# A change to a kernel

A Trainium2 kernel in Tile for eight cores. Each change is traced through the code before it is run; then its result is given, and at the end why.

## The inputs

From the reference program:

~~~python
D_MODEL = 1024
BATCH = 1
SEQ = 1024
DEPTH = 1
CHUNK = 64
PLE_DIM = 256
MIX_WIDTH = D_MODEL // 2
N_BRANCH = 3
A_HEAD_DIM = 64
A_HEADS = MIX_WIDTH // A_HEAD_DIM
A_LEFT_CHUNKS = 8
A_BAND = (A_LEFT_CHUNKS + 1) * CHUNK
REL_CLIP = 128
B_KERNEL = 31
C_HEAD_DIM = 128
C_HEADS = MIX_WIDTH // C_HEAD_DIM
C_CONV = 4
D_FF = 4 * D_MODEL
ALPHA = (2 * DEPTH) ** 0.25
BETA = (8 * DEPTH) ** -0.25
LN_EPS = 1e-5
RMS_EPS = 1e-6
NEG_INF = -1e30
IN_SIZES = ([MIX_WIDTH] * 3
            + [2 * MIX_WIDTH]
            + [MIX_WIDTH] * 4
            + [C_HEADS] * 2
            + [D_MODEL] * N_BRANCH)
IN_WIDTH = sum(IN_SIZES)
kernel_name = "hybrid_streaming_encoder_block"
_first_inputs = setup_float32
_narrow_inputs = setup_float32
~~~

The reference program's inputs, by name, type and shape, before any split over the cores:

~~~text
x: bfloat16 [1, 1024, 1024]
p: bfloat16 [1, 1, 1024, 256]
w_in: bfloat16 [1, 1024, 7688]
rel_bias: bfloat16 [1, 8, 257]
conv_w: bfloat16 [1, 31, 512]
conv_bias: bfloat16 [1, 512]
conv_ln_g: bfloat16 [1, 512]
conv_ln_b: bfloat16 [1, 512]
dn_conv_w: bfloat16 [1, 4, 1536]
dn_a_log: bfloat16 [1, 4]
dn_dt_bias: bfloat16 [1, 4]
dn_norm_g: bfloat16 [1, 128]
w_branch: bfloat16 [1, 3, 512, 1024]
w_out: bfloat16 [1, 1024, 1024]
ln1_g: bfloat16 [1, 1024]
ln1_b: bfloat16 [1, 1024]
w_up: bfloat16 [1, 1024, 4096]
w_down: bfloat16 [1, 4096, 1024]
w_pe_gate: bfloat16 [1, 1024, 1024]
w_pe_proj: bfloat16 [1, 256, 1024]
ln2_g: bfloat16 [1, 1024]
ln2_b: bfloat16 [1, 1024]
~~~

## The kernel

This version passes the check below.

~~~python
from contextlib import ExitStack
import ml_dtypes
import numpy as np
import concourse.bass as bass
from concourse import mybir
from concourse.alu_op_type import AluOpType as OP
BF = mybir.dt.bfloat16
F32 = mybir.dt.float32
AF = mybir.ActivationFunctionType
D = 1024
NT = 8
ALPHA = 2.0 ** 0.25
LN_EPS = 1e-5
RMS_EPS = 1e-6
G8 = [list(range(8))]
OFF_QA, OFF_KA, OFF_VA, OFF_UB = 0, 512, 1024, 1536
OFF_QC, OFF_KC, OFF_VC, OFF_ZC, OFF_BA, OFF_G = 2560, 3072, 3584, 4096, 4608, 4616
CORES = ("core_a", "core_b", "hbm")
def input_shard_spec():
    return {
        "p": (None, None, CORES, None),
        "rel_bias": (None, CORES, None),
        "conv_w": (None, None, CORES),
        "conv_bias": (None, CORES),
        "dn_a_log": (None, ("core_a", "core_b")),
        "dn_dt_bias": (None, ("core_a", "core_b")),
    }
def _consts():
    j = np.arange(128)[:, None]
    i = np.arange(128)[None, :]
    def level(b):
        return (j // (2 * b) == i // (2 * b)) & ((j // b) % 2 == 0) & ((i // b) % 2 == 1)
    blocks = [(j == i), (j < i), (j <= i), level(1)] + [level(1 << l).T for l in range(7)] + [j + i == 127]
    return np.concatenate(blocks, axis=1).astype(ml_dtypes.bfloat16)
def kernel(tc, ins, outs):
    nc = tc.nc
    x, w_in = ins["x"], ins["w_in"]
    pid = nc.sync.partition_id()
    pid_v = nc.vector.partition_id()
    head = nc.sync.snap(pid // 2)
    head_v = nc.vector.snap(pid_v // 2)
    cst = nc.inline_tensor(_consts(), name="cst")
    NCST = 12
    NW = 6
    with (
        tc.sbuf_pool(name="keep", bufs=1) as kp,
        tc.sbuf_pool(name="wt", bufs=1) as wt,
        tc.sbuf_pool(name="tmp", bufs=2) as tp,
        tc.psum_pool(name="ps", bufs=1) as ps,
        tc.tile_pool(name="dr", bufs=1, space=bass.MemoryType.DRAM) as dr,
    ):
        def pc(shape=(128, 512), dt=F32):
            return ps.tile(list(shape), dt, tag="c", name="pc", bufs=3)
        def pab(shape=(128, 512), dt=F32):
            return ps.tile(list(shape), dt, tag="ab", name="pab", bufs=2)
        def pf(shape=(128, 512), dt=F32):
            return ps.tile(list(shape), dt, tag="f", name="pf", bufs=2)
        def pg(shape=(128, 512), dt=F32):
            return ps.tile(list(shape), dt, tag="g", name="pg", bufs=1)
        dma = nc.sync.dma_start
        MUL, ADD, SUB, MAX, MIN = OP.mult, OP.add, OP.subtract, OP.max, OP.min
        V, S, P, T = nc.vector, nc.scalar, nc.gpsimd, nc.tensor
        def keep(shape, dt=BF, name=None, tag=None):
            return kp.tile(list(shape), dt, name=name, tag=tag or name)
        rA, rB, rC = [keep([128, 8, 64], BF, "r" + nm) for nm in "ABC"]
        stack = ExitStack()
        cc = stack.enter_context(tc.collective(replica_groups=G8, shared_outs=[rA[:], rB[:], rC[:]], sems=3))
        def exchange(i, r, src):
            inc = cc.remote_dma_broadcast_einops(r[:], src[:], remote_sem=cc.sems[i], rearrange="R P S F -> S P R F")
            cc.wait_inc(cc.sems[i], inc, acquire=[r[:]])
        cm = keep([128, NCST * 128], BF, "cm")
        dma(out=cm[:, 0:128], in_=cst[:, 0:128])
        ident = cm[:, 0:128]
        xs = wt.tile([128, NT, D], BF, tag="s0", name="xs")
        xv = x[0].rearrange("(t p) d -> p t d", p=128)
        def wload(dst, off, n, dyn=None):
            src = w_in[0][:, bass.ds(off + dyn, n)] if dyn is not None else w_in[0][:, off:off + n]
            dma(out=dst, in_=src.rearrange("(k p) c -> p k c", p=128))
        wC = keep([128, 8, 384], BF, "wC")
        wV = keep([128, 8, 72], BF, "wV")
        wA = keep([128, 8, 128], BF, "wA")
        wB = keep([128, 8, 128], BF, "wB")
        for t in range(6):
            dma(out=xs[:, t, :], in_=xv[:, t, :])
        wload(wV[:, :, 64:72], OFF_BA, 8)
        wload(wV[:, :, 0:64], OFF_VA, 64, pid * 64)
        for t in range(6, NT):
            dma(out=xs[:, t, :], in_=xv[:, t, :])
        wload(wC[:, :, 128:256], OFF_KC, 128, head * 128)
        dma(out=cm[:, 128:], in_=cst[:, 128:])
        wload(wC[:, :, 256:320], OFF_VC, 64, pid * 64)
        wload(wC[:, :, 0:128], OFF_QC, 128, head * 128)
        wload(wA[:, :, 0:64], OFF_QA, 64, pid * 64)
        wload(wA[:, :, 64:128], OFF_KA, 64, pid * 64)
        wload(wB[:, :, 0:64], OFF_UB, 64, pid * 64)
        wload(wB[:, :, 64:128], OFF_UB + 512, 64, pid * 64)
        pdma = P.dma_start
        dcf = keep([4, 1536], BF, "dcf", tag="egr")
        pdma(dcf[:], ins["dn_conv_w"][0])
        ab2 = keep([128, 2], BF, "ab2")
        pdma(ab2[:, 0:1], ins["dn_a_log"].broadcast_to([128, 1]))
        pdma(ab2[:, 1:2], ins["dn_dt_bias"].broadcast_to([128, 1]))
        rbv = keep([1, 257], BF, "rbv")
        pdma(rbv[:], ins["rel_bias"][0])
        cwn = keep([32, 128], BF, "cwn")
        cbias = keep([128, 64], BF, "cbias")
        pdma(cwn[0:31, 0:64], ins["conv_w"][0])
        pdma(cwn[0:31, 64:128], ins["conv_w"][0])
        pdma(cbias[:], ins["conv_bias"].broadcast_to([128, 64]))
        dcw = keep([4, 384], BF, "dcw")
        V.tensor_copy(out=dcw[:, 128:256], in_=dcf[:, bass.ds(head_v * 128 + 512, 128)])
        V.tensor_copy(out=dcw[:, 0:128], in_=dcf[:, bass.ds(head_v * 128, 128)])
        V.tensor_copy(out=dcw[:, 256:320], in_=dcf[:, bass.ds(pid_v * 64 + 1024, 64)])
        V.tensor_copy(out=dcw[:, 320:384], in_=dcf[:, bass.ds(pid_v * 64 + 1024, 64)])
        ext = keep([1, 768], BF, "ext")
        V.tensor_copy(out=ext[:, 0:511], in_=rbv[:, 256:257].broadcast_to([1, 511]))
        V.tensor_copy(out=ext[:, 511:767], in_=rbv[:, 256:0:-1])
        V.memset(ext[:, 767:768], 0.0)
        extd = dr.tile([1, 768], BF, name="extd")
        pdma(extd[:], ext[:])
        biasM = keep([128, 640], BF, "biasM")
        ed = extd[:]
        toep = bass.AP(tensor=ed.tensor, offset=ed.offset, ap=[[1, 128], [1, 640]])
        biasR = keep([128, 640], BF, "biasR")
        pdma(biasR[:], toep)
        zw = keep([128, 512], BF, "zw", tag="kq")
        V.memset(zw[:], 0.0)
        for _ in range(6):
            wp_ = pf()
            T.matmul(wp_[:], lhsT=zw[:, 0:128], rhs=zw[:], start=True, stop=True)
        xT = wt.tile([128, 8, D], BF, tag="s1", name="xT")
        def xpose(t):
            pt = (pc, pab)[t % 2]([128, 8, 128], BF)
            for k in range(8):
                T.transpose(pt[:, k, :], xs[:, t, k * 128:(k + 1) * 128], ident)
            if t % 2 == 0:
                V.tensor_copy(out=xT[:, :, t * 128:(t + 1) * 128], in_=pt[:])
            else:
                S.copy(out=xT[:, :, t * 128:(t + 1) * 128], in_=pt[:])
        for t in range(4):
            xpose(t)
        dwp = pf([128, 3, 4], BF)
        for i in range(3):
            T.transpose(dwp[:, i, :], dcw[:, i * 128:(i + 1) * 128], ident[0:4, 0:4])
        dws = keep([128, 3, 4], F32, "dws")
        V.tensor_copy(out=dws[:], in_=dwp[:])
        dg = keep([128, 3, 4, 128], BF, "dg")
        for i in (1, 0, 2):
            for k in range(4):
                V.tensor_scalar(dg[:, i, k, :], ident, dws[:, i, k:k + 1], None, MUL)
        for t in range(4, NT):
            xpose(t)
        xTo = keep([128, 8, 128], BF, "xTo")
        V.tensor_copy(out=xTo[:], in_=xT[:, :, bass.ds(pid_v * 128, 128)])
        big = []
        def load(dst, src):
            sv = src.rearrange("(k p) c -> p k c", p=128)
            step = max(1, 1024 // src.shape[1])
            for c in range(0, src.shape[0] // 128, step):
                ins_ = dma(out=dst[:, c:c + step, :], in_=sv[:, c:c + step, :])
                if len(big) >= 4:
                    tc.add_manual_dep(ins_.ins, big[-4].ins.name,
                                      mybir.DependencyInfo(mybir.DependencyClass.Sync, mybir.DependencyReason.DATA),
                                      reason="few loads in flight")
                big.append(ins_)
        wg = []
        for g in range(3):
            t_ = wt.tile([128, 8, D], BF, tag="s%d" % (2 + g), name="wg")
            load(t_, w_in[0][:, OFF_G + g * D:OFF_G + (g + 1) * D])
            wg.append(t_)
        u1 = wt.tile([128, 8, D], BF, tag="s5", name="u1")
        wz = u1[:, 0:4, :].rearrange("p a b -> p (a b)").rearrange("p (k c) -> p k c", k=8)
        load(wz, w_in[0][:, OFF_ZC:OFF_ZC + 512])
        def bcast(name, n, row):
            t_ = keep([128, n], BF, name)
            dma(out=t_[:], in_=row.broadcast_to([128, n]))
            return t_
        pv = keep([128, 256], BF, "pv")
        dma(out=pv[:], in_=ins["p"][0][0])
        wpp = keep([128, 2, D], BF, "wpp")
        dma(out=wpp[:], in_=ins["w_pe_proj"][0].rearrange("(k p) c -> p k c", p=128))
        cg = bcast("cg", 512, ins["conv_ln_g"])
        cb = bcast("cb", 512, ins["conv_ln_b"])
        ng = bcast("ng", 128, ins["dn_norm_g"])
        g1 = bcast("g1", D, ins["ln1_g"])
        b1 = bcast("b1", D, ins["ln1_b"])
        load(u1[:, 4:8, :], ins["w_branch"][0][0])
        strict, incl, lvl0 = cm[:, 128:256], cm[:, 256:384], cm[:, 384:512]
        lvlT = [cm[:, (4 + i) * 128:(5 + i) * 128] for i in range(7)]
        tri32 = keep([128, 128], F32, "tri32")
        P.tensor_copy(out=tri32[:], in_=incl)
        ones32 = keep([128, 128], F32, "ones32")
        P.memset(ones32[:], 1.0)
        onesb = keep([128, 1], BF, "onesb")
        P.memset(onesb[:], 1.0)
        half = keep([128, 16], F32, "half")
        P.memset(half[:, 0:8], -0.5)
        P.memset(half[:, 8:16], 0.5)
        vA = keep([128, 8, 64], BF, "vA")
        ba = keep([128, 2, 8], F32, "ba")
        for h in range(2):
            pt = pf([128, 4, 72])
            for t4 in range(4):
                t = h * 4 + t4
                for k in range(8):
                    T.matmul(pt[:, t4, :], lhsT=xT[:, k, t * 128:(t + 1) * 128], rhs=wV[:, k, :],
                             start=k == 0, stop=k == 7)
            S.copy(out=vA[:, h * 4:h * 4 + 4, :], in_=pt[:, :, 0:64])
            V.tensor_copy(out=ba[:, 0, h * 4:h * 4 + 4].unsqueeze(2), in_=pt[:, :, bass.ds(head_v + 64, 1)])
            V.tensor_copy(out=ba[:, 1, h * 4:h * 4 + 4].unsqueeze(2), in_=pt[:, :, bass.ds(head_v + 68, 1)])
        cwp = pf([128, 32], BF)
        T.transpose(cwp[:, 0:31], cwn[0:31, :], ident[0:31, 0:31])
        wl = keep([128, 16], F32, "wl")
        P.memset(wl[:], 0.0)
        V.tensor_scalar(wl[0:64, 0:15], cwp[0:64, 30:0:-2], 0.5, None, MUL)
        V.tensor_scalar(wl[0:64, 15:16], cwp[0:64, 0:1], 0.5, None, MUL)
        V.tensor_scalar(wl[64:128, 0:15], cwp[64:128, 29:0:-2], 0.5, None, MUL)
        id2 = keep([128, 64], BF, "id2")
        P.tensor_tensor(id2[:], cm[:, 0:64], cm[:, 64:128], ADD)
        Wc = keep([128, 16, 64], BF, "Wc")
        P.tensor_tensor(Wc[:], id2[:].unsqueeze(1).broadcast_to([128, 16, 64]),
                        wl[:].unsqueeze(2).broadcast_to([128, 16, 64]), MUL)
        beta = keep([128, 8], F32, "beta")
        S.activation(beta[:], ba[:, 0, :], AF.Tanh, scale=0.5)
        V.tensor_scalar(beta[:], beta[:], 1.0, 0.5, ADD, MUL)
        abf = keep([128, 2], F32, "abf")
        V.tensor_copy(out=abf[:], in_=ab2[:])
        nA = keep([128, 1], F32, "nA")
        S.activation(nA[:], abf[:, 0:1], AF.Exp)
        az = keep([128, 8], F32, "az")
        ax = keep([128, 8], F32, "ax")
        V.tensor_scalar(az[:], ba[:, 1, :], abf[:, 1:2], None, ADD)
        V.tensor_scalar(ax[:], az[:], -1.0, None, MUL)
        V.tensor_tensor(ax[:], ax[:], az[:], MIN)
        S.activation(ax[:], ax[:], AF.Exp)
        S.activation(ax[:], ax[:], AF.Ln, bias=1.0)
        V.scalar_tensor_tensor(az[:], az[:], 0.0, ax[:], MAX, ADD)
        gg = keep([128, 8], F32, "gg")
        V.tensor_scalar(gg[:], az[:], nA[:], -1.0, MUL, MUL)
        gcp = pf([128, 16])
        T.matmul(gcp[:, 0:8], lhsT=tri32[:], rhs=gg[:], start=True, stop=True)
        T.matmul(gcp[:, 8:16], lhsT=ones32[:], rhs=gg[:], start=True, stop=True)
        gcs = keep([128, 16], F32, "gcs")
        V.tensor_copy(out=gcs[:], in_=gcp[:])
        gc, gl = gcs[:, 0:8], gcs[:, 8:16]
        egs = keep([128, 16], F32, "egs")
        S.activation(egs[:], gcs[:], AF.Exp)
        egc, egl = egs[:, 0:8], egs[:, 8:16]
        kd = keep([128, 8], F32, "kd")
        V.tensor_tensor(kd[:], gl, gc, SUB)
        S.activation(kd[:], kd[:], AF.Exp)
        def mb(m, n=4):
            return m.unsqueeze(1).broadcast_to([128, n, 128])
        mid = wt.tile([128, 8, 8, 128], BF, tag="s0", name="mid")
        NTm, Em = mid[:, 0:5], mid[:, 5]
        P.memset(NTm.rearrange("p a b c -> p (a b c)"), 0.0)
        top = keep([128, 1], F32, "top")
        P.memset(top[:], 0.0)
        P.memset(top[0:64, :], 1.0)
        kq = keep([128, 8, 2, 128], BF, "kq")
        vT = keep([128, D], BF, "vT")
        V.tensor_copy(out=wC[:, :, 320:384], in_=wC[:, :, 256:320])
        sq = keep([128, 2, 8, 128], BF, "sq")
        hc = {}
        for i, nm in ((1, "k"), (0, "q"), (2, "v")):
            h_ = keep([128, 4 + D], BF, "hc" + nm)
            P.memset(h_[:, 0:4], 0.0)
            hc[i] = h_
        def project(i, ptile, ev):
            h_ = hc[i]
            for hf in range(2):
                pt = ptile()
                for k in range(8):
                    T.matmul(pt[:], lhsT=wC[:, k, i * 128:(i + 1) * 128], rhs=xT[:, k, hf * 512:(hf + 1) * 512],
                             start=k == 0, stop=k == 7)
                ev(out=h_[:, 4 + hf * 512:4 + (hf + 1) * 512], in_=pt[:])
            for hf in range(2):
                pt = ptile()
                for k in range(4):
                    o = 1 + k + hf * 512
                    T.matmul(pt[:], lhsT=dg[:, i, k, :], rhs=h_[:, o:o + 512], start=k == 0, stop=k == 3)
                th = tp.tile([128, 512], BF, tag="th", name="th", bufs=2)
                S.activation(th[:], pt[:], AF.Tanh, scale=0.5)
                if i == 2:
                    dst = vT[:, hf * 512:(hf + 1) * 512]
                    V.scalar_tensor_tensor(dst, th[:], 1.0, pt[:], ADD, MUL)
                else:
                    dst = kq[:, hf * 4:hf * 4 + 4, 1 - i, :]
                    V.scalar_tensor_tensor(dst, th[:].rearrange("p (a b) -> p a b", a=4), 1.0,
                                           pt[:].rearrange("p (a b) -> p a b", a=4), ADD, MUL)
                    (V if i == 1 else P).tensor_tensor(sq[:, 1 - i, hf * 4:hf * 4 + 4, :], dst, dst, MUL)
        ss = keep([128, 16], F32, "ss")
        def norms(i):
            pss = pf([128, 8])
            for n in range(8):
                T.matmul(pss[:, n:n + 1], lhsT=sq[:, i, n, :], rhs=onesb[:], start=True, stop=True)
            V.tensor_scalar(ss[:, i * 8:i * 8 + 8], pss[:], 4 * RMS_EPS, None, ADD)
        project(1, pc, V.tensor_copy)
        E = keep([128, 8, 128], BF, "E")
        egr = keep([128, 8, 128], BF, "egr")
        for h in range(2):
            hs = slice(h * 4, h * 4 + 4)
            gcr = pf([128, 4, 128])
            for n in range(4):
                T.matmul(gcr[:, n, :], lhsT=gg[:, h * 4 + n:h * 4 + n + 1].broadcast_to([128, 128]), rhs=tri32[:],
                         start=True, stop=True)
            earg = tp.tile([128, 4, 128], F32, tag="sb", name="earg", bufs=2)
            for n in range(4):
                m = h * 4 + n
                if h == 0:
                    V.tensor_scalar(earg[:, n, :], gcr[:, n, :], gc[:, m:m + 1], 0.0, SUB, MIN)
                else:
                    S.activation(earg[:, n, :], gcr[:, n, :], AF.Relu, bias=gc[:, m:m + 1], scale=-1.0)
            S.activation(E[:, hs, :], earg[:], AF.Exp, scale=1.0 if h == 0 else -1.0)
            P.tensor_tensor(Em[:, hs, :], E[:, hs, :], mb(incl), MUL)
            S.activation(egr[:, hs, :], gcr[:], AF.Exp)
        norms(0)
        rkb = keep([128, 8], F32, "rkb")
        rs2 = keep([128, 8], F32, "rs2")
        V.reciprocal(rs2[:], ss[:, 0:8])
        V.tensor_tensor(rkb[:], beta[:], rs2[:], MUL)
        def blk(ap, b, odd):
            return ap.rearrange("p n (a t b) -> p n a t b", t=2, b=b)[:, :, :, odd, :]
        def premask(eng, l, h):
            hs = slice(h * 4, h * 4 + 4)
            eng.tensor_tensor(blk(NTm[:, l - 1, hs, :], 1 << l, 0), blk(NT_[:, hs, :], 1 << l, 0),
                              blk(mb(lvlT[l]), 1 << l, 0), MUL)
        N_ = keep([128, 8, 128], BF, "N_")
        NT_ = keep([128, 8, 128], BF, "NT_")
        X = keep([128, 8, 128], BF, "X", tag="hck")
        XT = keep([128, 8, 128], BF, "XT")
        for h in range(2):
            hs = slice(h * 4, h * 4 + 4)
            gp = pc([128, 4, 128])
            for n in range(4):
                T.matmul(gp[:, n, :], lhsT=kq[:, h * 4 + n, 0, :], rhs=kq[:, h * 4 + n, 0, :], start=True, stop=True)
            for n in range(4):
                m = h * 4 + n
                if h == 0:
                    V.scalar_tensor_tensor(N_[:, m, :], gp[:, n, :], rkb[:, m:m + 1], E[:, m, :], MUL, MUL)
                else:
                    S.mul(out=N_[:, m, :], in_=gp[:, n, :], mul=rkb[:, m:m + 1])
            if h == 1:
                V.tensor_tensor(N_[:, hs, :], N_[:, hs, :], E[:, hs, :], MUL)
        for h in range(2):
            hs = slice(h * 4, h * 4 + 4)
            tq = pc([128, 4, 128], BF)
            for n in range(4):
                T.transpose(tq[:, n, :], N_[:, h * 4 + n, :], ident)
            S.copy(out=NT_[:, hs, :], in_=tq[:])
            V.tensor_tensor(X[:, hs, :], N_[:, hs, :], mb(lvl0), MUL)
            V.tensor_tensor(X[:, hs, :], mb(ident), X[:, hs, :], SUB)
            premask(V, 1, h)
        for h in range(2):
            hs = slice(h * 4, h * 4 + 4)
            tq = pc([128, 4, 128], BF)
            for n in range(4):
                T.transpose(tq[:, n, :], X[:, h * 4 + n, :], ident)
            S.copy(out=XT[:, hs, :], in_=tq[:])
        for l in range(2, 6):
            for h in range(2):
                premask(V if l == 2 else P, l, h)
        for l in range(1, 7):
            b = 1 << l
            Ys = []
            for h in range(2):
                Y = tp.tile([128, 4, 128], BF, tag="Y%d" % h, name="Y", bufs=1)
                yp = pc([128, 4, 128])
                for n in range(4):
                    m = h * 4 + n
                    if l < 6:
                        T.matmul(yp[:, n, :], lhsT=NTm[:, l - 1, m, :], rhs=X[:, m, :], start=True, stop=True)
                    else:
                        T.matmul(yp[:, n, 64:128], lhsT=NT_[:, m, :], rhs=X[:, m, 64:128], start=True, stop=True)
                if l < 6:
                    S.copy(out=Y[:], in_=yp[:])
                else:
                    S.mul(out=Y[:, :, 64:128], in_=yp[:, :, 64:128], mul=top[:, 0:1])
                Ys.append(Y)
            for h in range(2):
                hs = slice(h * 4, h * 4 + 4)
                Y = Ys[h]
                zp = pc([128, 2, 4, 64])
                for n in range(4):
                    m = h * 4 + n
                    T.matmul(zp[:, 0, n, :], lhsT=XT[:, m, :], rhs=blk(Y[:, n:n + 1, :], b, 1)[:, 0], start=True, stop=True)
                if l < 6:
                    for n in range(4):
                        m = h * 4 + n
                        T.matmul(zp[:, 1, n, :], lhsT=Y[:, n, :], rhs=blk(XT[:, m:m + 1, :], b, 0)[:, 0], start=True, stop=True)
                xo = blk(X[:, hs, :], b, 1)
                V.tensor_tensor(xo, xo, zp[:, 0].rearrange("p n (a b) -> p n a b", b=b), SUB)
                if l < 6:
                    xe = blk(XT[:, hs, :], b, 0)
                    V.tensor_tensor(xe, xe, zp[:, 1].rearrange("p n (a b) -> p n a b", b=b), SUB)
        gbp = pg([128, 16])
        for k in range(8):
            T.matmul(gbp[:, k:k + 1], lhsT=g1[:, k * 128:(k + 1) * 128], rhs=ident[:, 0:1], start=True, stop=True)
            T.matmul(gbp[:, 8 + k:9 + k], lhsT=b1[:, k * 128:(k + 1) * 128], rhs=ident[:, 0:1], start=True, stop=True)
        gbT = keep([128, 16], F32, "gbT")
        V.tensor_copy(out=gbT[:], in_=gbp[:])
        for c, e in ((0, 512), (512, 640)):
            bp = pg([128, e - c])
            T.matmul(bp[:], lhsT=cm[:, 11 * 128:12 * 128], rhs=biasR[:, c:e], start=True, stop=True)
            S.copy(out=biasM[:, c:e], in_=bp[:])
        V.memset(biasM[0:64, 576:640], -1e30)
        V.memset(biasM[64:128, 0:64], -1e30)
        rk = keep([128, 8], F32, "rk")
        rki = keep([128, 8], F32, "rki")
        rq = keep([128, 8], F32, "rq")
        brk = keep([128, 8], F32, "brk")
        P.tensor_tensor(rk[:], rs2[:], half[:, 8:16], OP.pow)
        V.scalar_tensor_tensor(rki[:], ss[:, 0:8], 0.5, rk[:], MUL, MUL)
        V.tensor_tensor(kd[:], kd[:], rk[:], MUL)
        V.tensor_tensor(brk[:], beta[:], rk[:], MUL)
        AK = keep([128, 8, 2, 128], BF, "AK")
        rhs = keep([128, 8, 192], BF, "rhs")
        tkp = pf([128, 8, 128], BF)
        for n in range(8):
            T.transpose(tkp[:, n, :], kq[:, n, 0, :], ident)
        for n in range(8):
            S.mul(out=rhs[:, n, 64:192], in_=tkp[:, n, :], mul=egc[:, n:n + 1])
        V.tensor_tensor(AK[:, :, 1, :], tkp[:], kd[:].unsqueeze(2).broadcast_to([128, 8, 128]), MUL)
        project(2, pab, V.tensor_copy)
        tvp = pf([128, 8, 128], BF)
        for n in range(8):
            T.transpose(tvp[:, n, :], vT[:, n * 128:(n + 1) * 128], ident)
        V.tensor_tensor(rhs[:, :, 0:64], tvp[:, :, 0:64], rki[:].unsqueeze(2).broadcast_to([128, 8, 64]), MUL)
        project(0, pab, S.copy)
        for h in range(2):
            gp = pf([128, 4, 128])
            for n in range(4):
                T.matmul(gp[:, n, :], lhsT=kq[:, h * 4 + n, 0, :], rhs=kq[:, h * 4 + n, 1, :], start=True, stop=True)
            for n in range(4):
                m = h * 4 + n
                V.scalar_tensor_tensor(AK[:, m, 0, :], gp[:, n, :], rk[:, m:m + 1], Em[:, m, :], MUL, MUL)
        qt = egr
        P.tensor_tensor(qt[:], kq[:, :, 1, :], egr[:], MUL)
        norms(1)
        P.tensor_tensor(rq[:], ss[:, 8:16], half[:, 0:8], OP.pow)
        V.tensor_scalar(rq[:], rq[:], 128.0 ** -0.5, None, MUL)
        UW = keep([128, 8, 192], BF, "UW", tag="dg")
        Qm = qt
        Nm = keep([128, 8, 128], BF, "Nm", tag="NT_")
        for n2 in range(4):
            ns = slice(n2 * 2, n2 * 2 + 2)
            pt = pc([128, 2, 256])
            for j in range(2):
                n = n2 * 2 + j
                T.matmul(pt[:, j, 0:192], lhsT=X[:, n, :], rhs=rhs[:, n, :], start=True, stop=True)
            V.tensor_tensor(UW[:, ns, :], pt[:, :, 0:192], brk[:, ns].unsqueeze(2).broadcast_to([128, 2, 192]), MUL)
        for n2 in range(4):
            ns = slice(n2 * 2, n2 * 2 + 2)
            pt = pc([128, 2, 256])
            for j in range(2):
                n = n2 * 2 + j
                T.matmul(pt[:, j, :], lhsT=UW[:, n, 64:192], rhs=AK[:, n, :, :].rearrange("p a b -> p (a b)"), start=True, stop=True)
            S.mul(out=Nm[:, ns, :], in_=pt[:, :, 128:256], mul=-1.0)
            V.tensor_tensor(Qm[:, ns, :], qt[:, ns, :], pt[:, :, 0:128], SUB)
        Sf = keep([128, 64], F32, "Sf")
        Sb = []
        for n in range(1, 8):
            m = n - 1
            pt = pc([128, 64])
            T.matmul(pt[:], lhsT=AK[:, m, 1, :], rhs=UW[:, m, 0:64], start=True, stop=m == 0)
            sb = keep([128, 64], BF, "Sb%d" % n)
            if m == 0:
                V.tensor_copy(out=sb[:], in_=pt[:])
                V.tensor_copy(out=Sf[:], in_=pt[:])
            else:
                T.matmul(pt[:], lhsT=Nm[:, m, :], rhs=Sb[-1][:], start=False, stop=True)
                V.scalar_tensor_tensor(sb[:], Sf[:], egl[:, m:m + 1], pt[:], MUL, ADD)
                if n < 7:
                    Sn = keep([128, 64], F32, "Sf%d" % n, tag="Sfa%d" % (n % 2))
                    V.scalar_tensor_tensor(Sn[:], Sf[:], egl[:, m:m + 1], pt[:], MUL, ADD)
                    Sf = Sn
            Sb.append(sb)
        yC = keep([128, 8, 64], BF, "yC")
        for h in range(2):
            hs = slice(h * 4, h * 4 + 4)
            pt = pc([128, 4, 64])
            for n4 in range(4):
                n = h * 4 + n4
                if n > 0:
                    T.matmul(pt[:, n4, :], lhsT=Qm[:, n, :], rhs=Sb[n - 1][:], start=True, stop=False)
                T.matmul(pt[:, n4, :], lhsT=AK[:, n, 0, :], rhs=UW[:, n, 0:64], start=n == 0, stop=True)
            V.tensor_tensor(yC[:, hs, :], pt[:], rq[:, hs].unsqueeze(2).broadcast_to([128, 4, 64]), MUL)
        exchange(2, rC, yC)
        KQ = keep([128, D], BF, "KQ")
        Q2 = keep([128, D], BF, "Q2")
        P.memset(Q2[0:64, :], 0.0)
        for hf in range(2):
            pt = pab()
            for k in range(8):
                T.matmul(pt[:], lhsT=wA[:, k, :], rhs=xT[:, k, hf * 512:(hf + 1) * 512], start=k == 0, stop=k == 7)
            V.tensor_copy(out=KQ[:, hf * 512:(hf + 1) * 512], in_=pt[:])
            S.mul(out=Q2[64:128, hf * 512:(hf + 1) * 512], in_=pt[0:64, :], mul=0.125)
        hd = keep([128, 33 + D], BF, "hd")
        P.memset(hd[:, 0:33], 0.0)
        for hf in range(2):
            pt = pab()
            for k in range(8):
                T.matmul(pt[:], lhsT=wB[:, k, :], rhs=xT[:, k, hf * 512:(hf + 1) * 512], start=k == 0, stop=k == 7)
            th = tp.tile([128, 512], BF, tag="th", name="th", bufs=2)
            S.activation(th[0:64, :], pt[64:128, :], AF.Tanh, scale=0.5)
            o = 32 + hf * 512
            V.scalar_tensor_tensor(hd[0:64, o:o + 512], th[0:64, :], 1.0, pt[0:64, :], ADD, MUL)
            n_ = 512 if hf == 0 else 511
            V.tensor_copy(out=hd[64:128, o + 1:o + 1 + n_], in_=hd[0:64, o:o + n_])
        thT = keep([128, 24, 128], BF, "thT")
        def gate(q, ptile):
            pt = ptile([128, 4, 128])
            for j in range(4):
                m = q * 4 + j
                for k in range(8):
                    T.matmul(pt[:, j, :], lhsT=wg[m // 8][:, k, (m % 8) * 128:(m % 8 + 1) * 128], rhs=xTo[:, k, :],
                             start=k == 0, stop=k == 7)
            S.activation(thT[:, q * 4:(q + 1) * 4, :], pt[:], AF.Tanh, scale=0.5)
        yB = keep([128, 8, 64], BF, "yB")
        pt = pc([128, 8, 64])
        for t in range(8):
            for s_ in range(16):
                o = 32 + t * 128 - 2 * s_
                T.matmul(pt[:, t, :], lhsT=hd[:, o:o + 128], rhs=Wc[:, s_, :], start=s_ == 0, stop=s_ == 15)
        V.tensor_tensor(yB[:], pt[:], cbias[:].unsqueeze(1).broadcast_to([128, 8, 64]), ADD)
        exchange(1, rB, yB)
        yA = keep([128, 8, 64], BF, "yA")
        soft = []
        def scores(t):
            k0 = max(0, t - 4)
            w = (t - k0 + 1) * 128
            b0 = 640 - w
            sb = tp.tile([128, 640], F32, tag="sb", name="sb", bufs=2)
            mx = tp.tile([128, 5], F32, tag="mx", name="mx", bufs=3)
            for c in range(0, w, 512):
                e = min(w, c + 512)
                sp = pab([128, e - c])
                T.matmul(sp[:], lhsT=Q2[:, t * 128:(t + 1) * 128], rhs=KQ[:, k0 * 128 + c:k0 * 128 + e],
                         start=True, stop=True)
                i = c // 512
                V.tensor_tensor_reduce(sb[:, c:e], sp[:], biasM[:, b0 + c:b0 + e], 1.0,
                                       -3.0e38 if c == 0 else mx[:, 0:1], ADD, MAX, mx[:, i:i + 1])
            V.tensor_scalar(mx[:, 2:3], mx[:, i:i + 1], -1.0, None, MUL)
            pr = tp.tile([128, 640], BF, tag="pr", name="pr")
            S.activation(pr[:, 0:w], sb[:, 0:w], AF.Exp, bias=mx[:, 2:3], accum_out=mx[:, 3:4])
            V.reciprocal(mx[:, 4:5], mx[:, 3:4])
            soft.append((k0, w // 128, pr, mx))
        def values(t):
            k0, nk, pr, mx = soft[t]
            w = nk * 128
            tpq = pf([128, 640], BF)
            for c in range(nk):
                T.transpose(tpq[:, c * 128:(c + 1) * 128], pr[:, c * 128:(c + 1) * 128], ident)
            prT = tp.tile([128, 640], BF, tag="prT", name="prT")
            if t % 2:
                V.tensor_copy(out=prT[:, 0:w], in_=tpq[:, 0:w])
            else:
                S.copy(out=prT[:, 0:w], in_=tpq[:, 0:w])
            po = pf([128, 64])
            for c in range(nk):
                T.matmul(po[:], lhsT=prT[:, c * 128:(c + 1) * 128], rhs=vA[:, k0 + c, :], start=c == 0, stop=c == nk - 1)
            S.mul(out=yA[:, t, :], in_=po[:], mul=mx[:, 4:5])
        scores(0)
        for t in range(1, 8):
            scores(t)
            values(t - 1)
        values(7)
        exchange(0, rA, yA)
        stack.close()
        xown = keep([128, D], BF, "xown", tag="XT")
        dma(out=xown[:], in_=x[0][bass.ds(pid * 128, 128), :])
        u2 = wt.tile([128, 8, D], BF, tag="s0", name="u2")
        wbr = [u1[:, 4:8, :], u2[:, 0:4, :], u2[:, 4:8, :]]
        for b in range(1, 3):
            load(wbr[b], ins["w_branch"][0][b])
        def wbig(src, tag):
            t_ = wt.tile([128, 8, D], BF, tag=tag, name="wbig")
            load(t_, src)
            return t_
        wo = wbig(ins["w_out"][0], "s1")
        wup = [wbig(ins["w_up"][0][:, u * D:(u + 1) * D], ("s2", "s3", "s4", "s0")[u]) for u in range(4)]
        wpg = wbig(ins["w_pe_gate"][0], "s5")
        gb2 = keep([128, 2, D], BF, "gb2", tag="wpp")
        dma(out=gb2[:, 0, :], in_=ins["ln2_g"].broadcast_to([128, D]))
        dma(out=gb2[:, 1, :], in_=ins["ln2_b"].broadcast_to([128, D]))
        g2, b2 = gb2[:, 0, :], gb2[:, 1, :]
        wdn = [wbig(ins["w_down"][0][u * D:(u + 1) * D, :], ("s1", "s2", "s3", "s4")[u]) for u in range(4)]
        for q in range(4):
            gate(q, pg)
        zs = keep([128, 512], BF, "zs", tag="wB")
        pt = pg()
        for k in range(8):
            T.matmul(pt[:], lhsT=xTo[:, k, :], rhs=wz[:, k, :], start=k == 0, stop=k == 7)
        th = tp.tile([128, 512], BF, tag="thb", name="thb", bufs=1)
        S.activation(th[:], pt[:], AF.Tanh, scale=0.5)
        V.scalar_tensor_tensor(zs[:], th[:], 1.0, pt[:], ADD, MUL)
        for q in range(4, 6):
            gate(q, pg)
        def rstd(dst, var, eps, mul=None):
            n = var.shape[1]
            V.tensor_scalar(dst, var, eps, None, ADD)
            P.tensor_tensor(dst, dst, half[:, 0:n], OP.pow)
            if mul:
                V.tensor_scalar(dst, dst, mul, None, MUL)
        yT = keep([128, 12, 128], BF, "yT", tag="rhs")
        def to_yT(src, i):
            tq = pab([128, 4, 128], BF)
            for k in range(4):
                T.transpose(tq[:, k, :], src[:, k * 128:(k + 1) * 128], ident)
            S.copy(out=yT[:, i * 4:i * 4 + 4, :], in_=tq[:])
        with tc.high_priority():
            zg = keep([128, 4, 128], BF, "zg", tag="hd")
            V.tensor_tensor(zg[:], zs[:].rearrange("p (a b) -> p a b", a=4), ng[:].unsqueeze(1).broadcast_to([128, 4, 128]), MUL)
            rc2 = rC[:].rearrange("p a b -> p (a b)").rearrange("p (h d) -> p h d", h=4)
            css = keep([128, 4], F32, "css")
            csq = keep([128, 128], F32, "csq")
            for h in range(4):
                S.activation(csq[:], rc2[:, h, :], AF.Square, accum_out=css[:, h:h + 1])
            V.tensor_scalar(css[:], css[:], 1.0 / 128, None, MUL)
            crs = keep([128, 4], F32, "crs")
            rstd(crs[:], css[:], RMS_EPS, 0.5)
            yc2 = keep([128, 4, 128], BF, "yc2", tag="Q2")
            for h in range(4):
                V.scalar_tensor_tensor(yc2[:, h, :], rc2[:, h, :], crs[:, h:h + 1], zg[:, h, :], MUL, MUL)
            rb2 = rB[:].rearrange("p a b -> p (a b)")
            bst = keep([128, 6], F32, "bst")
            bag = keep([128, 2], F32, "bag")
            V.bn_stats(bst[:], rb2)
            V.bn_aggr(bag[:], bst[:])
            brs = keep([128, 1], F32, "brs")
            rstd(brs[:], bag[:, 1:2], LN_EPS)
            t1 = keep([128, 512], F32, "t1", tag="N_")
            V.scalar_tensor_tensor(t1[:], rb2, bag[:, 0:1], cg[:], SUB, MUL)
            V.scalar_tensor_tensor(t1[:], t1[:], brs[:], cb[:], MUL, ADD)
            th = tp.tile([128, 512], BF, tag="thb", name="thb", bufs=1)
            S.activation(th[:], t1[:], AF.Tanh, scale=0.5)
            V.tensor_scalar(t1[:], t1[:], 0.5, None, MUL)
            yb2 = keep([128, 512], BF, "yb2", tag="KQ")
            V.scalar_tensor_tensor(yb2[:], th[:], 1.0, t1[:], ADD, MUL)
        to_yT(yc2[:].rearrange("p a b -> p (a b)"), 2)
        to_yT(yb2[:], 1)
        to_yT(rA[:].rearrange("p a b -> p (a b)"), 0)
        pT = keep([128, 2, 128], BF, "pT")
        tpp = pf([128, 2, 128], BF)
        for k in range(2):
            T.transpose(tpp[:, k, :], pv[:, k * 128:(k + 1) * 128], ident)
        V.tensor_copy(out=pT[:], in_=tpp[:])
        pj = keep([128, D], BF, "pj", tag="wA")
        for hf in range(2):
            pt = pf()
            for k in range(2):
                T.matmul(pt[:], lhsT=pT[:, k, :], rhs=wpp[:, k, hf * 512:(hf + 1) * 512], start=k == 0, stop=k == 1)
            S.mul(out=pj[:, hf * 512:(hf + 1) * 512], in_=pt[:], mul=0.5)
        th3 = thT[:].rearrange("p (b m) i -> p b m i", b=3)
        mixT = keep([128, 8, 128], BF, "mixT", tag="hcv")
        for m0 in range(0, 8, 2):
            pt = pc([128, 2, 2, 128])
            for b in range(1, 3):
                for m in range(m0, m0 + 2):
                    for k in range(4):
                        T.matmul(pt[:, b - 1, m - m0, :], lhsT=wbr[b][:, k, m * 128:(m + 1) * 128], rhs=yT[:, b * 4 + k, :],
                                 start=k == 0, stop=k == 3)
            tm = tp.tile([128, 2, 2, 128], BF, tag="Y%d" % (m0 // 2 % 2), name="tm", bufs=1)
            V.scalar_tensor_tensor(tm[:], th3[:, 1:3, m0:m0 + 2, :], 1.0, pt[:], ADD, MUL)
            V.tensor_tensor(mixT[:, m0:m0 + 2, :], tm[:, 0], tm[:, 1], ADD)
        for m0 in range(0, 8, 4):
            pt = pc([128, 4, 128])
            for m in range(m0, m0 + 4):
                for k in range(4):
                    T.matmul(pt[:, m - m0, :], lhsT=wbr[0][:, k, m * 128:(m + 1) * 128], rhs=yT[:, k, :],
                             start=k == 0, stop=k == 3)
            tm = tp.tile([128, 4, 128], BF, tag="Y%d" % (m0 // 4), name="tm", bufs=1)
            V.scalar_tensor_tensor(tm[:], th3[:, 0, m0:m0 + 4, :], 1.0, pt[:], ADD, MUL)
            V.tensor_tensor(mixT[:, m0:m0 + 4, :], mixT[:, m0:m0 + 4, :], tm[:], ADD)
        xa = keep([128, D], F32, "xa", tag="sq")
        V.tensor_scalar(xa[:], xown[:], ALPHA, None, MUL)
        parts = ((0, 512), (512, 768), (768, 1024))
        s1 = keep([128, 4, 6], F32, "s1")
        def stats(s_, src, c, e):
            for i in range(c, e, 256):
                V.bn_stats(s_[:, i // 256, :], src[:, i:i + 256])
        for i, (c, e) in enumerate(parts):
            po = (pf, pf, pg)[i]([128, e - c])
            for m in range(8):
                T.matmul(po[:], lhsT=mixT[:, m, :], rhs=wo[:, m, c:e], start=m == 0, stop=m == 7)
            V.scalar_tensor_tensor(xa[:, c:e], po[:], 0.5, xa[:, c:e], MUL, ADD)
            stats(s1, xa, c, e)
        def ln_scalars(s_, nm):
            a_ = keep([128, 2], F32, "a" + nm)
            r_ = keep([128, 1], F32, "r" + nm)
            V.bn_aggr(a_[:], s_[:])
            rstd(r_[:], a_[:, 1:2], LN_EPS)
            return a_, r_
        a1, r1 = ln_scalars(s1, "1")
        x1 = keep([128, D], BF, "x1", tag="E")
        x1T = keep([128, 8, 128], BF, "x1T", tag="egr")
        for hf in range(2):
            sl = slice(hf * 512, (hf + 1) * 512)
            V.tensor_scalar(x1[:, sl], xa[:, sl], a1[:, 0:1], r1[:, 0:1], SUB, MUL)
            tpp = pab([128, 4, 128], BF)
            for k in range(4):
                T.transpose(tpp[:, k, :], x1[:, hf * 512 + k * 128:hf * 512 + (k + 1) * 128], ident)
            for k in range(4):
                kk = hf * 4 + k
                if k % 2:
                    V.tensor_scalar(x1T[:, kk, :], tpp[:, k, :], gbT[:, kk:kk + 1], gbT[:, 8 + kk:9 + kk], MUL, ADD)
                else:
                    S.activation(x1T[:, kk, :], tpp[:, k, :], AF.Identity, bias=gbT[:, 8 + kk:9 + kk], scale=gbT[:, kk:kk + 1])
        V.tensor_tensor(x1[:], x1[:], g1[:], MUL)
        V.tensor_tensor(x1[:], x1[:], b1[:], ADD)
        hTs = [keep([128, 16, 128], BF, "hTa", tag="sq"), keep([128, 16, 128], BF, "hTb", tag="kq")]
        for q in range(8):
            pt = pc([128, 4, 128])
            for j in range(4):
                m = q * 4 + j
                for k in range(8):
                    T.matmul(pt[:, j, :], lhsT=wup[m // 8][:, k, (m % 8) * 128:(m % 8 + 1) * 128], rhs=x1T[:, k, :],
                             start=k == 0, stop=k == 7)
            rl = tp.tile([128, 4, 128], BF, tag="Y%d" % (q % 2), name="rl", bufs=1)
            S.activation(rl[:], pt[:], AF.Relu)
            V.tensor_tensor(hTs[q // 4][:, (q % 4) * 4:(q % 4 + 1) * 4, :], rl[:], rl[:], MUL)
        pe = keep([128, D], F32, "pe", tag="AK")
        xb = pe
        for hf in range(2):
            sl = slice(hf * 512, (hf + 1) * 512)
            pt = pab()
            for k in range(8):
                T.matmul(pt[:], lhsT=x1T[:, k, :], rhs=wpg[:, k, sl], start=k == 0, stop=k == 7)
            th = tp.tile([128, 512], BF, tag="th", name="th", bufs=2)
            S.activation(th[:], pt[:], AF.Tanh, scale=0.5)
            V.scalar_tensor_tensor(pe[:, sl], th[:], 1.0, pj[:, sl], ADD, MUL)
            V.scalar_tensor_tensor(xb[:, sl], x1[:, sl], ALPHA, pe[:, sl], MUL, ADD)
        s2 = keep([128, 4, 6], F32, "s2")
        pd = [t_([128, e - c]) for t_, (c, e) in zip((pf, pf, pg), parts)]
        def down(m, i):
            c, e = parts[i]
            T.matmul(pd[i][:], lhsT=hTs[m // 16][:, m % 16, :], rhs=wdn[m // 8][:, m % 8, c:e], start=m == 0, stop=m == 31)
        for m in range(24):
            for i in range(3):
                down(m, i)
        for i, (c, e) in enumerate(parts):
            for m in range(24, 32):
                down(m, i)
            V.tensor_tensor(xb[:, c:e], xb[:, c:e], pd[i][:], ADD)
            stats(s2, xb, c, e)
        a2, r2 = ln_scalars(s2, "2")
        yo = keep([128, D], BF, "yo", tag="hck")
        tt2 = keep([128, D], F32, "tt2", tag="kq")
        for hf in range(2):
            sl = slice(hf * 512, (hf + 1) * 512)
            V.scalar_tensor_tensor(tt2[:, sl], xb[:, sl], a2[:, 0:1], g2[:, sl], SUB, MUL)
            V.scalar_tensor_tensor(yo[:, sl], tt2[:, sl], r2[:, 0:1], b2[:, sl], MUL, ADD)
        ev = wt.tile([128, 8, D], BF, tag="s5", name="ev")
        with tc.collective(replica_groups=G8, shared_outs=[ev[:]], sems=1) as cc:
            (sem,) = cc.sems
            inc = cc.remote_dma_broadcast_einops(ev[:], yo[:], remote_sem=sem, repeat="R p f -> S p R f")
            cc.wait_inc(sem, inc, acquire=[ev[:]])
        ov = outs[0][0].rearrange("(r p) d -> p r d", p=128)
        for r in range(8):
            dma(out=ov[:, r, :], in_=ev[:, r, :])
~~~

## The check

Each version is built for the chip and then run in the instruction-level simulator with its race detector on. The run must end, and the outputs must be finite and agree with the reference within bounds. A version can fail by a data race, a semaphore race, a deadlock, NaN or inf, wrong values, a read of memory that it has not written, or a refusal by the build. The simulator fills memory that was never written with NaN and refuses most reads of bytes that still belong to an earlier tile. Tile gives a tile its slot at its first write; tiles of one tag take their slots in the order in which the code first writes them, while other ready work may be reordered; a deadlock over slots is found when the kernel is built. The race detector takes semaphore waits and drains, with what follows from them, as order. Queue order serves between TensorE's matmuls and transposes, except in the row-tile case below; on another engine it does not order a compute instruction's write after an earlier compute instruction's read, whatever the distance. It also counts as data races, when nothing orders them, two engines on one PSUM bank and 32-partition quadrant, reads included; two matmuls from different row tiles of one tiling mode into one bank and quadrant; and two Pool instructions in which different Q7 cores both read or both write the same 16 partitions, the cores being counted from each operand's start partition. A wait on an engine's compute instruction covers its earlier compute instructions. Most reads of SBUF or PSUM bytes last written under another tensor's name are refused, padding included.

## Change 1, to the kernel above

~~~diff
--- before.py
+++ after.py
@@ -393,18 +393,6 @@
                 if l < 6:
                     xe = blk(XT[:, hs, :], b, 0)
                     V.tensor_tensor(xe, xe, zp[:, 1].rearrange("p n (a b) -> p n a b", b=b), SUB)
-        gbp = pg([128, 16])
-        for k in range(8):
-            T.matmul(gbp[:, k:k + 1], lhsT=g1[:, k * 128:(k + 1) * 128], rhs=ident[:, 0:1], start=True, stop=True)
-            T.matmul(gbp[:, 8 + k:9 + k], lhsT=b1[:, k * 128:(k + 1) * 128], rhs=ident[:, 0:1], start=True, stop=True)
-        gbT = keep([128, 16], F32, "gbT")
-        V.tensor_copy(out=gbT[:], in_=gbp[:])
-        for c, e in ((0, 512), (512, 640)):
-            bp = pg([128, e - c])
-            T.matmul(bp[:], lhsT=cm[:, 11 * 128:12 * 128], rhs=biasR[:, c:e], start=True, stop=True)
-            S.copy(out=biasM[:, c:e], in_=bp[:])
-        V.memset(biasM[0:64, 576:640], -1e30)
-        V.memset(biasM[64:128, 0:64], -1e30)
         rk = keep([128, 8], F32, "rk")
         rki = keep([128, 8], F32, "rki")
         rq = keep([128, 8], F32, "rq")
@@ -439,6 +427,12 @@
         norms(1)
         P.tensor_tensor(rq[:], ss[:, 8:16], half[:, 0:8], OP.pow)
         V.tensor_scalar(rq[:], rq[:], 128.0 ** -0.5, None, MUL)
+        for c, e in ((0, 512), (512, 640)):
+            bp = pf([128, e - c])
+            T.matmul(bp[:], lhsT=cm[:, 11 * 128:12 * 128], rhs=biasR[:, c:e], start=True, stop=True)
+            S.copy(out=biasM[:, c:e], in_=bp[:])
+        V.memset(biasM[0:64, 576:640], -1e30)
+        V.memset(biasM[64:128, 0:64], -1e30)
         UW = keep([128, 8, 192], BF, "UW", tag="dg")
         Qm = qt
         Nm = keep([128, 8, 128], BF, "Nm", tag="NT_")
@@ -507,15 +501,6 @@
             V.scalar_tensor_tensor(hd[0:64, o:o + 512], th[0:64, :], 1.0, pt[0:64, :], ADD, MUL)
             n_ = 512 if hf == 0 else 511
             V.tensor_copy(out=hd[64:128, o + 1:o + 1 + n_], in_=hd[0:64, o:o + n_])
-        thT = keep([128, 24, 128], BF, "thT")
-        def gate(q, ptile):
-            pt = ptile([128, 4, 128])
-            for j in range(4):
-                m = q * 4 + j
-                for k in range(8):
-                    T.matmul(pt[:, j, :], lhsT=wg[m // 8][:, k, (m % 8) * 128:(m % 8 + 1) * 128], rhs=xTo[:, k, :],
-                             start=k == 0, stop=k == 7)
-            S.activation(thT[:, q * 4:(q + 1) * 4, :], pt[:], AF.Tanh, scale=0.5)
         yB = keep([128, 8, 64], BF, "yB")
         pt = pc([128, 8, 64])
         for t in range(8):
@@ -560,15 +545,87 @@
             for c in range(nk):
                 T.matmul(po[:], lhsT=prT[:, c * 128:(c + 1) * 128], rhs=vA[:, k0 + c, :], start=c == 0, stop=c == nk - 1)
             S.mul(out=yA[:, t, :], in_=po[:], mul=mx[:, 4:5])
-        scores(0)
-        for t in range(1, 8):
-            scores(t)
-            values(t - 1)
-        values(7)
-        exchange(0, rA, yA)
+        thT = keep([128, 24, 128], BF, "thT")
+        def gate(q, ptile):
+            pt = ptile([128, 4, 128])
+            for j in range(4):
+                m = q * 4 + j
+                for k in range(8):
+                    T.matmul(pt[:, j, :], lhsT=wg[m // 8][:, k, (m % 8) * 128:(m % 8 + 1) * 128], rhs=xTo[:, k, :],
+                             start=k == 0, stop=k == 7)
+            S.activation(thT[:, q * 4:(q + 1) * 4, :], pt[:], AF.Tanh, scale=0.5)
+        for q in range(4):
+            gate(q, pg)
+        zs = keep([128, 512], BF, "zs", tag="wB")
+        pt = pg()
+        for k in range(8):
+            T.matmul(pt[:], lhsT=xTo[:, k, :], rhs=wz[:, k, :], start=k == 0, stop=k == 7)
+        th = tp.tile([128, 512], BF, tag="thb", name="thb", bufs=1)
+        S.activation(th[:], pt[:], AF.Tanh, scale=0.5)
+        V.scalar_tensor_tensor(zs[:], th[:], 1.0, pt[:], ADD, MUL)
+        def rstd(dst, var, eps, mul=None):
+            n = var.shape[1]
+            V.tensor_scalar(dst, var, eps, None, ADD)
+            P.tensor_tensor(dst, dst, half[:, 0:n], OP.pow)
+            if mul:
+                V.tensor_scalar(dst, dst, mul, None, MUL)
+        yT = keep([128, 12, 128], BF, "yT", tag="rhs")
+        def to_yT(src, i):
+            tq = pab([128, 4, 128], BF)
+            for k in range(4):
+                T.transpose(tq[:, k, :], src[:, k * 128:(k + 1) * 128], ident)
+            S.copy(out=yT[:, i * 4:i * 4 + 4, :], in_=tq[:])
+        with tc.manual_schedule(engines={mybir.EngineType.DVE, mybir.EngineType.Activation, mybir.EngineType.Pool}):
+            scores(0)
+            for t in range(1, 4):
+                scores(t)
+                values(t - 1)
+            rc2 = rC[:].rearrange("p a b -> p (a b)").rearrange("p (h d) -> p h d", h=4)
+            css = keep([128, 4], F32, "css")
+            csq = keep([128, 128], F32, "csq")
+            for h in range(4):
+                S.activation(csq[:], rc2[:, h, :], AF.Square, accum_out=css[:, h:h + 1])
+            V.tensor_scalar(css[:], css[:], 1.0 / 128, None, MUL)
+            crs = keep([128, 4], F32, "crs")
+            rstd(crs[:], css[:], RMS_EPS, 0.5)
+            scores(4)
+            values(3)
+            rb2 = rB[:].rearrange("p a b -> p (a b)")
+            bst = keep([128, 6], F32, "bst")
+            bag = keep([128, 2], F32, "bag")
+            V.bn_stats(bst[:], rb2)
+            V.bn_aggr(bag[:], bst[:])
+            brs = keep([128, 1], F32, "brs")
+            rstd(brs[:], bag[:, 1:2], LN_EPS)
+            zg = keep([128, 4, 128], BF, "zg", tag="hd")
+            V.tensor_tensor(zg[:], zs[:].rearrange("p (a b) -> p a b", a=4), ng[:].unsqueeze(1).broadcast_to([128, 4, 128]), MUL)
+            yc2 = keep([128, 4, 128], BF, "yc2", tag="Q2")
+            for h in range(4):
+                V.scalar_tensor_tensor(yc2[:, h, :], rc2[:, h, :], crs[:, h:h + 1], zg[:, h, :], MUL, MUL)
+            scores(5)
+            values(4)
+            t1 = keep([128, 512], F32, "t1", tag="N_")
+            V.scalar_tensor_tensor(t1[:], rb2, bag[:, 0:1], cg[:], SUB, MUL)
+            V.scalar_tensor_tensor(t1[:], t1[:], brs[:], cb[:], MUL, ADD)
+            scores(6)
+            values(5)
+            th = tp.tile([128, 512], BF, tag="thb", name="thb", bufs=1)
+            S.activation(th[:], t1[:], AF.Tanh, scale=0.5)
+            V.tensor_scalar(t1[:], t1[:], 0.5, None, MUL)
+            yb2 = keep([128, 512], BF, "yb2", tag="KQ")
+            V.scalar_tensor_tensor(yb2[:], th[:], 1.0, t1[:], ADD, MUL)
+            scores(7)
+            values(6)
+            values(7)
+            exchange(0, rA, yA)
         stack.close()
         xown = keep([128, D], BF, "xown", tag="XT")
         dma(out=xown[:], in_=x[0][bass.ds(pid * 128, 128), :])
+        to_yT(yc2[:].rearrange("p a b -> p (a b)"), 2)
+        to_yT(yb2[:], 1)
+        to_yT(rA[:].rearrange("p a b -> p (a b)"), 0)
+        for q in range(4, 6):
+            gate(q, pg)
         u2 = wt.tile([128, 8, D], BF, tag="s0", name="u2")
         wbr = [u1[:, 4:8, :], u2[:, 0:4, :], u2[:, 4:8, :]]
         for b in range(1, 3):
@@ -585,61 +642,6 @@
         dma(out=gb2[:, 1, :], in_=ins["ln2_b"].broadcast_to([128, D]))
         g2, b2 = gb2[:, 0, :], gb2[:, 1, :]
         wdn = [wbig(ins["w_down"][0][u * D:(u + 1) * D, :], ("s1", "s2", "s3", "s4")[u]) for u in range(4)]
-        for q in range(4):
-            gate(q, pg)
-        zs = keep([128, 512], BF, "zs", tag="wB")
-        pt = pg()
-        for k in range(8):
-            T.matmul(pt[:], lhsT=xTo[:, k, :], rhs=wz[:, k, :], start=k == 0, stop=k == 7)
-        th = tp.tile([128, 512], BF, tag="thb", name="thb", bufs=1)
-        S.activation(th[:], pt[:], AF.Tanh, scale=0.5)
-        V.scalar_tensor_tensor(zs[:], th[:], 1.0, pt[:], ADD, MUL)
-        for q in range(4, 6):
-            gate(q, pg)
-        def rstd(dst, var, eps, mul=None):
-            n = var.shape[1]
-            V.tensor_scalar(dst, var, eps, None, ADD)
-            P.tensor_tensor(dst, dst, half[:, 0:n], OP.pow)
-            if mul:
-                V.tensor_scalar(dst, dst, mul, None, MUL)
-        yT = keep([128, 12, 128], BF, "yT", tag="rhs")
-        def to_yT(src, i):
-            tq = pab([128, 4, 128], BF)
-            for k in range(4):
-                T.transpose(tq[:, k, :], src[:, k * 128:(k + 1) * 128], ident)
-            S.copy(out=yT[:, i * 4:i * 4 + 4, :], in_=tq[:])
-        with tc.high_priority():
-            zg = keep([128, 4, 128], BF, "zg", tag="hd")
-            V.tensor_tensor(zg[:], zs[:].rearrange("p (a b) -> p a b", a=4), ng[:].unsqueeze(1).broadcast_to([128, 4, 128]), MUL)
-            rc2 = rC[:].rearrange("p a b -> p (a b)").rearrange("p (h d) -> p h d", h=4)
-            css = keep([128, 4], F32, "css")
-            csq = keep([128, 128], F32, "csq")
-            for h in range(4):
-                S.activation(csq[:], rc2[:, h, :], AF.Square, accum_out=css[:, h:h + 1])
-            V.tensor_scalar(css[:], css[:], 1.0 / 128, None, MUL)
-            crs = keep([128, 4], F32, "crs")
-            rstd(crs[:], css[:], RMS_EPS, 0.5)
-            yc2 = keep([128, 4, 128], BF, "yc2", tag="Q2")
-            for h in range(4):
-                V.scalar_tensor_tensor(yc2[:, h, :], rc2[:, h, :], crs[:, h:h + 1], zg[:, h, :], MUL, MUL)
-            rb2 = rB[:].rearrange("p a b -> p (a b)")
-            bst = keep([128, 6], F32, "bst")
-            bag = keep([128, 2], F32, "bag")
-            V.bn_stats(bst[:], rb2)
-            V.bn_aggr(bag[:], bst[:])
-            brs = keep([128, 1], F32, "brs")
-            rstd(brs[:], bag[:, 1:2], LN_EPS)
-            t1 = keep([128, 512], F32, "t1", tag="N_")
-            V.scalar_tensor_tensor(t1[:], rb2, bag[:, 0:1], cg[:], SUB, MUL)
-            V.scalar_tensor_tensor(t1[:], t1[:], brs[:], cb[:], MUL, ADD)
-            th = tp.tile([128, 512], BF, tag="thb", name="thb", bufs=1)
-            S.activation(th[:], t1[:], AF.Tanh, scale=0.5)
-            V.tensor_scalar(t1[:], t1[:], 0.5, None, MUL)
-            yb2 = keep([128, 512], BF, "yb2", tag="KQ")
-            V.scalar_tensor_tensor(yb2[:], th[:], 1.0, t1[:], ADD, MUL)
-        to_yT(yc2[:].rearrange("p a b -> p (a b)"), 2)
-        to_yT(yb2[:], 1)
-        to_yT(rA[:].rearrange("p a b -> p (a b)"), 0)
         pT = keep([128, 2, 128], BF, "pT")
         tpp = pf([128, 2, 128], BF)
         for k in range(2):
@@ -674,6 +676,12 @@
             V.tensor_tensor(mixT[:, m0:m0 + 4, :], mixT[:, m0:m0 + 4, :], tm[:], ADD)
         xa = keep([128, D], F32, "xa", tag="sq")
         V.tensor_scalar(xa[:], xown[:], ALPHA, None, MUL)
+        gbp = pg([128, 16])
+        for k in range(8):
+            T.matmul(gbp[:, k:k + 1], lhsT=g1[:, k * 128:(k + 1) * 128], rhs=ident[:, 0:1], start=True, stop=True)
+            T.matmul(gbp[:, 8 + k:9 + k], lhsT=b1[:, k * 128:(k + 1) * 128], rhs=ident[:, 0:1], start=True, stop=True)
+        gbT = keep([128, 16], F32, "gbT")
+        V.tensor_copy(out=gbT[:], in_=gbp[:])
         parts = ((0, 512), (512, 768), (768, 1024))
         s1 = keep([128, 4, 6], F32, "s1")
         def stats(s_, src, c, e):
~~~

### Trace

1. The hunks, in diff order.
 - Hunk 1 removes the `gbp`/`gbT` block and the `biasM` block (both on tag "g", 1 slot) after the solve loop.
 - Hunk 2 re-adds the `biasM` block after `norms(1)`, now with `pf` (tag "f", 2 slots).
 - Hunk 3 removes `thT`/`gate` ahead of `yB`.
 - Hunk 4 re-adds `thT`, `gate`, gates 0 to 3, `zs` (tag "wB"), `rstd`, `yT` (tag "rhs") and `to_yT`. It then puts the scores loop and the branch B and C post-processing into `tc.manual_schedule` for DVE, Activation and Pool. New positions: `zg` (tag "hd"), `yc2` (tag "Q2"), `t1` (tag "N_"), `yb2` (tag "KQ"). `to_yT` and gates 4 and 5 follow `stack.close()`.
 - Hunk 5 removes the old copies of those, `tc.high_priority()` included.
 - Hunk 6 re-adds `gbp`/`gbT` after `xa`.

2. `biasM` through `pf`. The tiles are `[128, 512]` F32 (2048 bytes, one bank) and `[128, 128]`. `cm[:, 11 * 128:12 * 128]` is the last constant block and `biasR` was loaded early. `S.copy` fills columns 0:512 and 512:640, then the two V memsets overwrite corners of the same tile, so Tile tracks them as write after write. The first reader is `scores(0)`, later in the code. This one closes on the copy preceding `scores`.

3. `gbp` after `xa`. `g1` and `b1` are still live, since x1 is multiplied by `g1[:]` and `b1[:]` is added to it later. `gbT` is first read in the `x1T` loop, below its new place. The "g" slot is next taken by the third part of `po`, after `V.tensor_copy(out=gbT[:], in_=gbp[:])` frees it. No hazard remains here.

4. Gates and `zs` ahead of the scores. `gate(q, pg)` reads `wg[m // 8]` for m from 0 to 15 and `xTo`, all loaded or copied above. `zs` takes tag "wB", whose last reader is the `wB` projection, earlier in the code. Gates 4 and 5 read `wg[2]` (m = 16 to 23) before `wup` claims "s4", so the s2 to s4 order holds. `wz` lies in `u1`, which "s5" hands to `wpg` only later. These tags are consistent.

5. `zg` on "hd" and `t1` on "N_". `hd` is last read by the `yB` convolution matmuls, all traced before the block. `N_` is last read by its transposes and the `lvl0` product, far earlier. Neither waits on anything that follows it. `yT` on "rhs" is first written after the block, when `rhs` has long been read by the UW matmuls.

6. `rC` and `rB` reads. Can they precede arrival? `exchange(2, rC, yC)` and `exchange(1, rB, yB)` stand above, each with `cc.wait_inc(..., acquire=[r[:]])`, which puts the readers behind the increment. `rA` is read by `to_yT` only after `exchange(0, rA, yA)`. Order is given.

7. `yc2` on tag "Q2". `keep` draws from pool "keep" with `bufs=1`, and `Q2` was made with `keep([128, D], BF, "Q2")`, so its tag is "Q2" too. There is one slot. The first write of `yc2` is `V.scalar_tensor_tensor(yc2[:, h, :], ...)` for h = 0, placed after `values(3)` and before `scores(5)`. Who still reads `Q2`? `scores(t)` has `T.matmul(sp[:], lhsT=Q2[:, t * 128:(t + 1) * 128], ...)`. At t = 5, 6 and 7 it reads columns 640:768, 768:896 and 896:1024. So three trips of reads are written after the first write of the successor tile.

8. Could that still be resolved by delaying the write? A slot becomes free when the old tile's accessors are done, so `yc2` needs the matmuls of `scores(7)` finished. In the original, the same writes came after all scores in the code. Here the write is a DVE instruction inside `tc.manual_schedule(engines={DVE, Activation, Pool})`, which by its engine set keeps DVE in written order. DVE's next work after the four `yc2` writes is the `V.tensor_tensor_reduce` of `scores(5)`.

9. Can TensorE alone finish `scores(5)` to `scores(7)`? TensorE is not in the engine set, so its matmuls may run ahead. Each `scores` with t of 4 or more has w = 640: chunks 0:512 and 512:640, that is two `pab` tiles. Tag "ab" has `bufs=2`. `scores(5)` fills both slots. They are freed by the two `V.tensor_tensor_reduce(sb[:, c:e], sp[:], ...)`, which stand on DVE behind the blocked `yc2` write. `scores(6)` would need two more `pab` tiles and gets none, so `scores(7)` never issues its matmuls.

10. The cycle: `yc2` write waits for the release of `Q2`; that release waits for the `scores(7)` matmuls; those wait for "ab" slots; those wait for the DVE reduces of `scores(5)`; those sit behind the `yc2` write in DVE's order. Nothing breaks it. With more "ab" slots it would be escapable, but there are only two.

11. `yb2` on "KQ", the same question. Its first write comes before `scores(7)`, whose matmul reads `KQ[:, k0 * 128 + c:k0 * 128 + e]` with k0 = 3. At that point `scores(6)`'s reduces are done, and the two `pab` tiles of `scores(7)` can be filled by TensorE alone, so `KQ` could be released. This one is not a second cycle in itself; the `yc2` one is met first.

12. Could the fault show as a stale read instead? That would need the slot to be handed to `yc2` while `Q2` has readers left. Slots are granted on release, and the release depends on every accessor, so the grant stays pending and the slot shortage is found while the kernel is built.

13. Weighing: the moved bias and gate blocks, the exchanges and the other tags all hold. The `Q2` slot cycle depends on no timing, since DVE's order is fixed by the manual schedule and "ab" has two slots. The expected result is a deadlock, reported at build.

Verdict before the run: it deadlocks (chance of passing: 4 in 100).

### Result

The version deadlocked.

~~~text
concourse.bass_interp.DeadlockException: Deadlock detected!
Tile gb2_1787 (needed by I-1788, InstDMACopy from kernel.py::641) is waiting for a slot of tag 'wpp' of pool 'keep' (bufs=1); all of that tag's slots are held by wpp_319.
Tile pab_1561 (needed by I-1562, InstMatmult from kernel.py::523) is waiting for a slot of tag 'ab' of pool 'ps' (bufs=2); all of that tag's slots are held by pab_1531, pab_1534.
Tile wbig_1769 (needed by I-1770, InstDMACopy from kernel.py::160) is waiting for a slot of tag 's0' of pool 'wt' (bufs=1); all of that tag's slots are held by u2_1724.
Tile yc2_1524 (needed by I-1525, InstTensorScalarPtr from kernel.py::604) is waiting for a slot of tag 'Q2' of pool 'keep' (bufs=1); all of that tag's slots are held by Q2_1077.
If the tiles on a line above must be live at the same time, raise bufs= for their tag or give some of them another tag.
Core 0, ins I-1526, InstTensorScalarPtr from kernel.py::604 deadlocked waiting for instruction I-1525, InstTensorScalarPtr from kernel.py::604 to start in instruction I-1526
Core 0, ins I-1527, InstTensorScalarPtr from kernel.py::604 deadlocked waiting for instruction I-1526, InstTensorScalarPtr from kernel.py::604 to start in instruction I-1527
Core 0, ins I-1533, InstCustomDveAnt from kernel.py::526 deadlocked waiting for instruction I-1528, InstTensorScalarPtr from kernel.py::604 to start in instruction I-1533
Core 0, ins I-1536, InstCustomDveAnt from kernel.py::526 deadlocked waiting for instruction I-1533, InstCustomDveAnt from kernel.py::526 to complete in instruction I-1536
Core 0, ins I-1537, InstTensorScalarPtr from kernel.py::528 deadlocked waiting for instruction I-1536, InstCustomDveAnt from kernel.py::526 to complete in instruction I-1537
Core 0, ins I-1539, InstActivation from kernel.py::530 deadlocked waiting for instruction I-1533, InstCustomDveAnt from kernel.py::526 to complete in instruction I-1539
[cut]
~~~

## Trying a fix

Step 10 found this cycle: yc2_1524 (I-1525) waits for Q2_1077, and pab_1561 (I-1562) waits behind pab_1531 and pab_1534, whose reduces I-1533 and I-1536 stand behind it. The message is cut. `yc2` needs a slot already dead; `yb2` on "KQ" gets one too.

~~~diff
--- before.py
+++ after.py
@@ -600,5 +600,5 @@
             zg = keep([128, 4, 128], BF, "zg", tag="hd")
             V.tensor_tensor(zg[:], zs[:].rearrange("p (a b) -> p a b", a=4), ng[:].unsqueeze(1).broadcast_to([128, 4, 128]), MUL)
-            yc2 = keep([128, 4, 128], BF, "yc2", tag="Q2")
+            yc2 = keep([128, 4, 128], BF, "yc2", tag="hck")
             for h in range(4):
                 V.scalar_tensor_tensor(yc2[:, h, :], rc2[:, h, :], crs[:, h:h + 1], zg[:, h, :], MUL, MUL)
@@ -613,5 +613,5 @@
             S.activation(th[:], t1[:], AF.Tanh, scale=0.5)
             V.tensor_scalar(t1[:], t1[:], 0.5, None, MUL)
-            yb2 = keep([128, 512], BF, "yb2", tag="KQ")
+            yb2 = keep([128, 512], BF, "yb2", tag="hcq")
             V.scalar_tensor_tensor(yb2[:], th[:], 1.0, t1[:], ADD, MUL)
             scores(7)
~~~

Tag "hck" is last held by `X`, read for the last time by the `UW` matmuls; "hcq" by the q history, read last in `project(0)`. Both precede the scores, and `yo` takes "hck" only after `yc2` is transposed. Each new tile needs 1024 bytes in a larger slot, so space does not grow. The `mx`, `pr`, `sb` and "f" slots turn over in written order. A hidden fault in the manual schedule around the exchanges remains the main risk. Chance of passing: 85 in 100.

The patched version passed the check.

The run confirms that both retags together remove the slot deadlock and bring no race or wrong value; the patched version was not run on a chip. It cures the fault: each tile takes a slot whose earlier tile has its last reader written before the block, so no order is added and no part of the change is given up. The `yb2` retag is not proven needed, since no run tested it alone.

## Why change 1 failed

The deciding rule is that a one-slot tag passes on only when every access to the old tile is done, and a write that waits for the slot holds whatever follows it on an engine kept in written order. The rule on slots comes from the way Tile assigns them at the first write; the held order of DVE comes from `tc.manual_schedule`, and the message bears it out. Before the change the line with tag "Q2" stood after `values(7)` and `exchange(0, rA, yA)`, so every read of `Q2` was written ahead of it.

On a chip. The build stops while the instructions are being ordered, so no program exists and nothing reaches a chip.

The trace in hindsight. Steps 7 to 10 hold and decided it.

Step 8's reading of `tc.manual_schedule` rested on its name and engine set; the waits of I-1526 on I-1525 and of I-1533 on I-1528 bear it out. Step 12's doubt, stale read or pending grant, is settled by the reported slot wait.

Step 11, that `yb2` on "KQ" makes no cycle of its own, stays open: the first build stopped earlier, and the patched version moves that tile to "hcq" as well. Step 10's remark about more "ab" slots was not run.

To carry over. When work is moved earlier under a manual schedule that fixes an engine's order, check for each moved tile on a one-slot tag that the old tile's last reader is written before its first write, or can run without anything queued behind that write, counting the PSUM slots the reader needs.
